# A change to a kernel

A Trainium2 kernel in Tile. Each change is traced through the code before it is run; then its result is given, and at the end why.

## The inputs

From the reference program:

~~~python
D_MODEL = 1024
BATCH = 1
SEQ = 1024
DEPTH = 2
DEC_BATCH = 8
DEC_SEQ = 1
PAST_LEN = 2048
PAGE_SIZE = 128
HEAD_DIM = 64
SELF_WIDTH = 3 * D_MODEL // 4
N_HEADS_FOX = SELF_WIDTH // HEAD_DIM
N_HEADS_DIFF = SELF_WIDTH // (2 * HEAD_DIM)
N_MEM = 256
N_HEADS_MEM = 4
MEM_WIDTH = D_MODEL - SELF_WIDTH
MEM_HEAD_DIM = MEM_WIDTH // N_HEADS_MEM
D_FF = -(-8 * D_MODEL // (3 * 256)) * 256
ROPE_THETA = 10000.0
Q_BLOCK = 128
NORM_EPS = 1e-6
NEG_INF = -1e30
N_FOX = (DEPTH + 1) // 2
N_DIFF = DEPTH // 2
FOX_IN = 3 * SELF_WIDTH + N_HEADS_FOX + MEM_WIDTH
DIFF_IN = 3 * SELF_WIDTH + MEM_WIDTH
POOL_NUM, POOL_DEN = 5, 4
FORGET_BIAS_INIT = 2.0
kernel_name = 'fox_diff_memory_hybrid_step'
~~~

The reference program's inputs, by name, type and shape:

~~~text
x_prompt: float32 [1, 1024, 1024]
x_sample: float32 [8, 1, 1024]
cache_fox_k: float32 [1, 160, 128, 12, 64]
cache_fox_v: float32 [1, 160, 128, 12, 64]
cache_fox_logf: float32 [1, 160, 128, 12]
cache_diff_k: float32 [1, 160, 128, 6, 128]
cache_diff_v: float32 [1, 160, 128, 6, 128]
cache_mem_k: float32 [2, 8, 256, 4, 64]
cache_mem_v: float32 [2, 8, 256, 4, 64]
page_table: int32 [8, 16]
mem_prompt: float32 [1, 256, 1024]
w_in_fox: float32 [1, 1024, 2572]
b_f_fox: float32 [1, 12]
w_in_diff: float32 [1, 1024, 2560]
lam_q1: float32 [1, 64]
lam_k1: float32 [1, 64]
lam_q2: float32 [1, 64]
lam_k2: float32 [1, 64]
g_subln: float32 [1, 128]
g_pre_mix: float32 [2, 1024]
g_post_mix: float32 [2, 1024]
g_pre_ffn: float32 [2, 1024]
g_post_ffn: float32 [2, 1024]
g_mem: float32 [2, 1024]
w_mem_kv: float32 [2, 1024, 512]
w_out: float32 [2, 1024, 1024]
w_gate_up: float32 [2, 1024, 5632]
w_down: float32 [2, 2816, 1024]
~~~

## The kernel

This version passes the check below. Parts that the changes do not touch are left out, as marked.

~~~python
import math
from collections import deque
from contextlib import ExitStack, nullcontext
import concourse.bass as bass
import concourse.tile as tile
from concourse import mybir
from concourse._compat import with_exitstack
F32 = mybir.dt.float32
F32R = mybir.dt.float32r
I32 = mybir.dt.int32
AF = mybir.ActivationFunctionType
ALU = mybir.AluOpType
AX = mybir.AxisListType.X
PSUM = bass.MemoryType.PSUM
D = 1024
NT = 8
NS = 8
SW = 768
DFF = 2816
NFF = DFF // 128
NPG = 16
EPS = 1e-6
# ... lines 23 to 36 stand in the diff
class Pinned:
    def __init__(self, tc):
        self.tc, self.eng, self.last, self.now = tc, tc.nc.tensor, None, 0.0
# ... lines 40 to 50 left out
    def transpose(self, out, x, ident):
        self.pin(self.eng.transpose(out, x, ident), 2 * math.prod(x.shape[1:]))
class Part:
    def __init__(self, makers, ticks):
        self.makers, self.ticks, self.left = makers, ticks, len(makers)
class Step:
    def __init__(self, tc, io, ctx):
        self.tc, self.nc, self.io, self.ctx = tc, tc.nc, io, ctx
        nc = self.nc
# ... lines 60 to 66 stand in the diff
        cp = self.const = ctx.enter_context(tc.tile_pool(name="const", bufs=1))
        self.xpool = ctx.enter_context(tc.tile_pool(name="xpool", bufs=1))
        self.dec = Tags(
            ctx.enter_context(tc.tile_pool(name="dec", bufs=1)),
# ... lines 71 to 93 stand in the diff
        self.banks = banks
        self.ps = cx.enter_context(self.tc.tile_pool(name=name, bufs=1, space=PSUM, reuse_waits="tile"))
    def b1(self, name):
        return self.bank("t", name)
    def bg(self, name):
        return self.bank("g", name)
    def b2(self, name):
        return self.bank("s2", name, 1024)
    def d3(self, name, n=768):
        return self.dec.tile([128, 792], F32, name=name, tag="d3")[:, :n]
    def hi(self, out, src):
        self.nc.scalar.activation(out, src, AF.Copy)
    def lo(self, out, src, hi, eng=None):
        (eng or self.nc.vector).tensor_tensor(out, src, hi.bitcast(F32), op=ALU.subtract)
    def wunit(self, pool, src, n, name):
        nc = self.nc
        step = pool.step
        got = []
        for i in range(0, 8, step):
            raw = pool.tile([128, step, n], F32, name=f"r_{name}{i}", tag="wraw")
            self.last_w = nc.sync.dma_start(raw, src[:, i : i + step, :]).ins
            h = pool.tile([128, step, n], F32R, name=f"h_{name}{i}", tag="whi")
# ... lines 116 to 142 stand in the diff
        for p in parts:
            m, first = len(p.makers) - 1, n - self.ahead - (1.25 if len(p.makers) > len(p.ticks) else 0.0)
            due += [(first - 1.5 * (m - i), p, make) for i, make in enumerate(p.makers)]
            self.ticks.extend((p, t) for t in p.ticks)
            n += len(p.ticks)
        self.makers.extend(sorted(due, key=lambda x: x[0]))
        self.i, self.lead, self.done = 0, lead, 0
        self.step = n / (beats - lead) if beats else 1.0
    def make(self, now):
        begun, self.made = self.made, []
        for p, m in begun:
            if next(m, 1) is None:
                self.made.append((p, m))
            else:
                p.left -= 1
        if self.makers and self.makers[0][0] <= now:
            _, p, m = self.makers.popleft()
            m = m()
            next(m)
            self.made.append((p, m))
# ... lines 163 to 165 left out
        now = (self.i - self.lead) * self.step
# ... lines 167 to 179 left out
    def rest(self, flush=False):
        while self.ticks:
            self.beat()
        while flush and self.pend:
            self.pend.popleft()()
    def mm3(self, ps, w, x, m, n, mid=None):
# ... lines 186 to 195 left out
    def gbcast(self, pool, row, name):
        t = pool.tile([128, D], F32, name=name, tag="gb")
        self.nc.sync.dma_start(t, row.broadcast_to([128, D]))
        return t
    def rstd(self, pool, ss, r, n, name, cols=1):
        nc = self.nc
        t = pool.tile([128, cols], F32, name=name, tag="st")
# ... lines 203 to 207 left out
        ss = pool.tile([128, 1], F32, name=name, tag="st")
        self.nc.scalar.activation(junk[:r], src, AF.Square, accum_out=ss[:r])
        return ss
    def norm(self, pool, h, r, g, xn, name):
        ss = self.sumsq(pool, h[:r], r, xn, f"ss_{name}")
# ... lines 213 to 224 stand in the diff
        n = THIRDS[t][2]
        return self.xpool.tile([128, 8, 2, n], F32R, name=name, tag="x" + "ABC"[t])
    def load_h(self, pool, ti, src, name):
        h = pool.tile([128, D], F32, name=name, tag="nat")
        r = self.rows(ti)
        self.nc.sync.dma_start(h[:r], src(ti))
        return h
    def finish_tile(self, pool, acc, o, ti, hsrc, hdst, g_post, g_pre, x, name):
# ... lines 233 to 238 left out
        y = pool.tile([128, D], F32, name=f"yn_{name}", tag="nat")
        ss = self.sumsq(pool, yp[:r], r, y, f"sy_{name}")
        rs = self.rstd(pool, ss[:r], r, D, f"ry_{name}")
        nc.vector.scalar_tensor_tensor(y[:r], yp[:r], rs[:r], g_post[:r], op0=ALU.mult, op1=ALU.mult)
        nc.vector.tensor_tensor(h[:r], h[:r], y[:r], op=ALU.add)
# ... lines 244 to 251 stand in the diff
            s = src[64 * e : 64 * e + 64, :n]
            same = qq[e][64 * e : 64 * e + 64, c0 : c0 + n]
# ... lines 254 to 273 left out
        rows = slice(64 * e, 64 * e + 64)
        q = slice(qb * 128, qb * 128 + 128)
        for o, k0, n in segs:
# ... lines 277 to 286 left out
        nm = pool.tile([128, 1], F32, name=f"nm_{name}", tag="sm")
# ... lines 288 to 299 left out
        p = pool.tile([128, n], F32, name=f"p_{name}", tag="pS" if n == 512 else "p")
# ... lines 301 to 303 left out
        return p
# ... lines 305 to 311 stand in the diff
        return t
    def mem_part(self, pool, qq, ql, kk, vs, e, g, dst, name):
        nc = self.nc
        name = f"{name}{e}{g}"
        got = {}
        sm = lambda n: pool.tile([128, 2], F32, name=f"{n}_{name}", tag="sm")
# ... lines 318 to 357 left out
        pe, got = {}, {}
        l = pool.tile([128, 2], F32, name=f"l_{name}", tag="sm")
        r = pool.tile([128, 2], F32, name=f"r_{name}", tag="sm")
# ... lines 361 to 373 left out
                f = pool.tile([128, 1], F32, name=f"f_{name}", tag="sm")
# ... lines 375 to 398 left out
    def decode(self, l, st):
        nc, dec, io = self.nc, self.dec, self.io
        kc, vc = (io["cache_fox_k"], io["cache_fox_v"]) if l == 0 else (io["cache_diff_k"], io["cache_diff_v"])
        kc = kc.rearrange("o n t h d -> (o n) t (h d)")
        vc = vc.rearrange("o n t h d -> (o n) t (h d)")
        t3 = lambda n: self.d3(f"{n}_{l}")
        sm = lambda n, c=1: dec.tile([128, c], F32, name=f"{n}_{l}", tag=f"ds{c}")
        s = st["s"]
        s4 = s.rearrange("p (b h g) -> p b h g", b=8, g=16)
        def page(src, b, g, name):
            if st.get("sums") and len(asked) % 3 == 2:
                t = st["sums"].tile([128, 768], F32, name=f"{name}_{l}", tag="pg")
            else:
                t = t3(name)
            with ExitStack() as cx:
                for ins in (asked[-3:-2] or []) + ([self.last_w] if self.last_w else []):
                    cx.enter_context(self.tc.issue_after(ins))
                rv = nc.sync.value_load(self.pt[0:1, b * 16 + g : b * 16 + g + 1], min_val=0, max_val=159)
            asked.append(nc.sync.dma_start(t, src[bass.ds(rv, 1)].rearrange("o t d -> (o t) d")).ins)
            return t
# ... lines 419 to 472 left out
        for x, (col, _) in zip(xm, cols):
# ... lines 474 to 477 left out
        for i, (_, sel) in enumerate(cols):
            self.pe.matmul(ob[:, i * 48 : i * 48 + 48], sel, xm[i], start=True, stop=True)
        nc.vector.tensor_copy(sc[:, : len(cols)], ob[:, : 48 * len(cols)].rearrange("p (i c) -> p i c", c=48))
# ... lines 481 to 513 stand in the diff
                    tp[:, hp * 128 : hp * 128 + 128], acc[:, hp * 128 : hp * 128 + 128], self.ident
                )
# ... lines 516 to 521 stand in the diff
        nc.vector.tensor_tensor(otf, otf, tmp, op=ALU.add)
        if l == 0:
            nc.vector.tensor_tensor(otf, otf, sc[:, 1], op=ALU.mult)
        else:
# ... lines 526 to 529 left out
            rs = self.rstd(dec, sp[:, :48], 128, 128, f"drs_{l}", 48)
            nc.vector.tensor_tensor(otf, otf, rs, op=ALU.mult)
            nc.vector.tensor_scalar(otf, otf, st["gsubcol"], None, op0=ALU.mult)
# ... lines 533 to 538 stand in the diff
        for b in range(8):
            q = t3(f"qmb{b}")
# ... lines 541 to 543 left out
            nc.vector.tensor_tensor(k, k, q[:, :256].unsqueeze(1).to_broadcast([128, 2, 256]), op=ALU.mult)
# ... lines 545 to 551 stand in the diff
        cd = dec.tile([96, 96], F32, name=f"cdm_{l}", tag="n96b")
        nc.vector.tensor_scalar(cd[:32, :32], self.ident[:32, :32], rl[:32], None, op0=ALU.mult)
# ... lines 554 to 566 left out
        late = None
        for b in range(8):
            v = t3(f"mvp{b}")[:, :512].rearrange("p (c d) -> p c d", c=2)
            nc.sync.dma_start(v, mv[b].rearrange("(c p) h d -> p c (h d)", p=128))
            for c in range(2):
                vv = v[:, c].rearrange("p (h d) -> p h d", d=64)
                nc.vector.tensor_tensor(
# ... lines 574 to 580 stand in the diff
        yield 4.0
        gather(*late)
# ... lines 583 to 585 left out
        nc, io = self.nc, self.io
# ... lines 587 to 596 left out
        for h0 in range(0, 12, 4):
# ... lines 598 to 600 left out
            lt = pool.tile([128, 512], F32, name=f"lt{h0}", tag="pS")
            wm = pool.tile([128, 512], F32, name=f"wm{h0}", tag="pS")
# ... lines 603 to 615 left out
    def small_softmax(self, dec, s, s3, nc_, snew, name):
        nc = self.nc
        sm = lambda n: dec.tile([128, 1], F32, name=f"{n}_{name}", tag="ds1")
# ... lines 619 to 625 stand in the diff
        nc.vector.tensor_reduce(m[:nc_], tp[:nc_, :128], axis=AX, op=ALU.max)
        if snew is not None:
# ... lines 628 to 651 left out
    def memory_norm(self, l, pool, st):
        nc, io = self.nc, self.io
        tg = Tags(pool.pool, pool.bufs, {"nat": "p", "gb": "u4"})
        g = self.gbcast(tg, io["g_mem"][l : l + 1], f"gm{l}")
# ... lines 656 to 666 stand in the diff
        ov = io["mem_v_prompt"][l, 0].rearrange("(t p) h d -> p t (h d)", p=128)
        def natural(c, f):
            tp = self.to_nat(f, 2, f"mn{l}{c}")
            cs = slice((c % 2) * 128, (c % 2) * 128 + 128)
            nat = st["mv"][:, :, cs] if c >= 2 else pool.tile([128, 3, 128], F32, name=f"mnat{l}{c}", tag="nt")[:, :2]
            nc.vector.tensor_copy(nat, tp[:, :2])
            nc.sync.dma_start((ok if c < 2 else ov)[:, :, cs], nat)
            return
            yield
        def block(c):
            x = st["mx"]
            if c == 0:
                kk = pool.tile([128, 4, 256], F32R, name=f"mkk{l}", tag="u4")
                st["mkk"] = [kk[:, h] for h in range(4)]
                st["mv"] = pool.tile([128, 2, 256], F32, name=f"mv{l}", tag="u4")
            w = self.wcols(wp, io["w_mem_kv"][l], c * 128, 128, f"mkv{l}{c}")
            ps = self.bg(f"mkv{l}{c}")
            self.mm3(ps, w, lambda k, j: x[k // 2][:, k % 2, j], 128, 256)
            f = pool.tile([128, 384], F32, name=f"mf{l}{c}", tag="kvf")[:, :256]
            nc.scalar.activation(f, ps[:, :256], AF.Copy)
            if c < 2:
                self.k_split(ps, 256, 0, st["mkk"][2 * c : 2 * c + 2])
            self.spawn(natural(c, f), 3.0)
            self.beat()
        return [lambda c=c: block(c) for c in range(4)]
    def fox_gates(self, w_in, wp, pool, xs, st):
        nc, io = self.nc, self.io
# ... lines 694 to 696 left out
        scr = st["c8"] = self.tc.dram_tile([12, 1024], F32, name="c8scr")
        def after(t, t0, nt, z):
# ... lines 699 to 709 left out
            nc.sync.dma_start(st["lfscr"], lfs)
# ... lines 711 to 725 stand in the diff
            if not ws:
# ... lines 727 to 734 stand in the diff
            nc.scalar.activation(e, e, AF.Exp, scale=-1.0)
            nc.vector.tensor_scalar(u, e, 1.0, None, op0=ALU.add)
# ... lines 737 to 739 left out
            nc.vector.scalar_tensor_tensor(d, d, 0.0, d, op0=ALU.is_equal, op1=ALU.add)
            nc.vector.reciprocal(d, d)
# ... lines 742 to 748 stand in the diff
        nc = self.nc
        f = pool.tile([128, 384], F32, name=f"rf_{name}", tag="kvf")
        nc.scalar.activation(f[:, :n], ps[:, :n], AF.Copy)
        sw = pool.tile([128, 384], F32, name=f"rs_{name}", tag="rsw")
# ... lines 753 to 756 left out
        c0 = THIRDS[t][0] * 128
# ... lines 758 to 761 left out
    def sample_q(self, l, w_in, wp, xs, st):
        nc, dec = self.nc, self.dec
        got = []
# ... lines 765 to 779 left out
        def rows(q):
            if l == 1:
                t = [self.d3(f"qt{l}{i}")[:8] for i in range(2)]
                c = st["rs"].unsqueeze(1)
                v = lambda a, i: a.rearrange("p (h e d) -> p h e d", e=2, d=32)[:, :, i, :]
                cos, sin = (c[:, :, i * 32 : i * 32 + 32].to_broadcast([8, 12, 32]) for i in range(2))
                nc.vector.tensor_tensor(v(t[0], 0), v(q, 0), cos, op=ALU.mult)
                nc.vector.tensor_tensor(v(t[0], 1), v(q, 1), cos, op=ALU.mult)
                nc.vector.tensor_tensor(v(t[1], 0), v(q, 1), sin, op=ALU.mult)
                nc.vector.tensor_tensor(v(t[1], 1), v(q, 0), sin, op=ALU.mult)
                nc.vector.tensor_tensor(v(q, 0), v(t[0], 0), v(t[1], 0), op=ALU.subtract)
                nc.vector.tensor_tensor(v(q, 1), v(t[0], 1), v(t[1], 1), op=ALU.add)
            nc.sync.dma_start(st["qscr"], q)
        return [lambda u=u: block(u) for u in range(6)]
# ... lines 794 to 800 stand in the diff
                cx.enter_context(tc.tile_pool(name=f"wq{l}", bufs=1, reuse_waits="tile")),
                {"wraw": 3, "whi": 3, "wlo": 3}, step=4,
# ... lines 803 to 812 stand in the diff
            ready = begin(Tags(main.pool, main.bufs, {"nat": "u4", "gb": "u4"}))
            def qkt(nm):
                return [main.tile([128, 1024], F32R, name=f"{nm}{l}{e}", tag="u4") for e in range(2)]
# ... lines 816 to 841 left out
            def mem_parts(c, r, pairs):
                vs = lambda kb, e: st["mv"][:, kb, (2 * c + e) * 64 : (2 * c + e) * 64 + 64]
                out = []
                for g in pairs:
                    for e in range(2):
                        c0 = SW + c * 128 + e * 64
                        out.append(self.mem_part(
                            main, r["qq"], r["ql"], st["mkk"][2 * c : 2 * c + 2], vs, e, g,
                            lambda i, c0=c0: st["mN"][i][:, c0 : c0 + 64], f"m{l}{c}",
                        ))
                return out
# ... lines 853 to 868 left out
            def project(hp, r, units=(0, 1, 2), thirds=(0, 1, 2)):
                for a in units:
# ... lines 871 to 878 left out
                    for t in thirds:
# ... lines 880 to 890 left out
                        else:
                            if a == 1:
                                self.k_split(src, ks(t), t0 * 128, r["kk"])
                            if src is ps:
                                f = main.tile([128, 384], F32, name=f"f{nm}", tag="kvf")
# ... lines 896 to 902 stand in the diff
                if l == 1:
                    vs = lambda kb: r["v"][:, kb]
                    def done(av, rl, name, qb):
# ... lines 906 to 908 left out
                        ss = main.tile([128, 1], F32, name=f"ss_{name}", tag="sm")
                        nc.scalar.activation(t, o, AF.Square, accum_out=ss)
                        rs = self.rstd(main, ss, 128, 128, f"rs_{name}")
                        nc.vector.scalar_tensor_tensor(o, o, rs, st["gsub"], op0=ALU.mult, op1=ALU.mult)
# ... lines 913 to 923 left out
                        rows[e] = main.tile([128, 1024], F32, name=f"bc{hp}{e}", tag="u4")
# ... lines 925 to 942 left out
            if l == 1:
# ... lines 944 to 948 left out
                gsub = st["gsub"] = main.tile([128, 128], F32, name="gsub", tag="gsub")
                nc.sync.dma_start(gsub, io["g_subln"][0:1].broadcast_to([128, 128]))
# ... lines 951 to 982 stand in the diff
            else:
                self.begin(parts(5, rs[5]), 12)
                mem_project(0, rs[6])
                self.rest()
# ... lines 987 to 994 stand in the diff
        nc, io, cp = self.nc, self.io, self.const
# ... lines 996 to 1012 left out
        rs = cp.tile([8, 64], F32, name="rs")
# ... lines 1014 to 1016 left out
        ti = THIRDS[t][0] + i
        c = slice(i * 128, i * 128 + 128)
        mn = pool.tile([128, 1024], F32, name=f"mn{l}{ti}", tag="nat")
# ... lines 1020 to 1026 left out
    def gather(self, pool, l, t, put, st, delay=0.0, step=3.0):
# ... lines 1028 to 1030 left out
    def out_proj(self, l, t, wp, x, acc):
        n = THIRDS[t][2]
        for d in range(8):
            w = self.wcols(wp, self.io["w_out"][l], d * 128, 128, f"wo{l}{t}{d}")
            ps = self.bg(f"wo{l}{t}{d}")
# ... lines 1036 to 1045 stand in the diff
        wg, wd = io["w_gate_up"][l], io["w_down"][l]
        nch = NFF // 2
        alone = len(thirds) == 1
        def gate_up(c, ts, gt):
            for j in range(2):
# ... lines 1051 to 1061 left out
                for t in ts:
                    n = THIRDS[t][2]
                    ps = self.bg(f"gu{l}{t}{f}")
# ... lines 1065 to 1071 stand in the diff
                    self.beat()
        def down(c, ts, gt):
# ... lines 1074 to 1080 left out
            for t in ts:
                n = THIRDS[t][2]
                for d in range(8):
# ... lines 1084 to 1089 left out
                    if c == 0:
                        nc.scalar.activation(acc[t](d), ps[:, :n], AF.Copy)
# ... lines 1092 to 1111 stand in the diff
        yout = lambda ti: io["y_prompt"][0, ti * 128 : ti * 128 + 128, :] if ti < 8 else io["y_sample"][:, 0, :]
        hscr = {}
        def scr(key):
            def f(ti):
                if (key, ti) not in hscr:
                    hscr[key, ti] = tc.dram_tile([self.rows(ti), D], F32, name=f"h_{key}_{ti}")
                return hscr[key, ti]
# ... lines 1119 to 1143 stand in the diff
                "qmscr": tc.dram_tile([8, 256], F32, name=f"qmscr{l}"),
                "mN": [tc.dram_tile([128, 1024], F32, name=f"mN{l}{i}") for i in range(8)],
                "vsT": cp.tile([128, 6, 8], F32, name=f"vsT{l}", tag="vsT"),
                "smT": cp.tile([128, 8, 2, 8], F32R, name=f"smT{l}", tag="smT"),
# ... lines 1148 to 1153 left out
            with ExitStack() as cx:
                self.phase(cx, f"pf{l}", FFN)
                wp = Tags(
                    cx.enter_context(tc.tile_pool(name=f"wf{l}", bufs=1, reuse_waits="tile")),
                    {"wraw": 3, "whi": 3, "wlo": 3},
                )
                pool = Tags(
                    cx.enter_context(tc.tile_pool(name=f"f{l}", bufs=1, reuse_waits="tile")),
# ... lines 1162 to 1178 left out
                    a4 = [pool.tile([128, 2, 384], F32, name=f"yo{l}{t}{i}", tag="vacc") for i in range(4)]
# ... lines 1180 to 1182 left out
                aB = sums(1)
# ... lines 1184 to 1193 stand in the diff
                def between(c):
                    if c == LATE:
                        self.settle(True)
                        for j in range(2):
                            nc.vector.tensor_copy(mC[:, :, j, 256:264], st["smT"][:, :, j].bitcast(F32))
                        aC = sums(2)
                        self.out_proj(l, 2, wp, self.cols(mC, 0, 264), aC)
                        xf[2] = self.xtile(2, f"xf{l}2")
                        self.finish(pool, aC, 2, h0, h1, gp, gq, xf[2], f"o{l}")
# ... lines 1203 to 1222 left out
            def begin(pool, l=l, done=done, io=io):
# ... lines 1224 to 1230 stand in the diff
    Step(tc, io, ctx).run()
# ... lines 1232 to 1278 left out
def kernel(**inputs):
# ... lines 1280 to 1285 left out
    arrays, io = {}, {}
    given = {n: inputs[n] for n in _INS}
    given.update(_constants())
    for name, a in given.items():
        a = _np.ascontiguousarray(a)
        arrays[f"in_{name}_dram"] = a
        io[name] = nc.dram_tensor(f"in_{name}_dram", a.shape, _mybir.dt.from_np(a.dtype), kind="ExternalInput").ap()
    for i, (name, shape) in enumerate(_OUTS):
        io[name] = nc.dram_tensor(f"out_{i}_dram", shape, F32, kind="ExternalOutput").ap()
# ... lines 1295 to 1298 left out
~~~

## The check

Each version is built for the chip and then run in the instruction-level simulator with its race detector on. The run must end, and the outputs must be finite and agree with the reference within bounds. A version can fail by a data race, a semaphore race, a deadlock, NaN or inf, wrong values, a read of memory that it has not written, or a refusal by the build. The simulator fills memory that was never written with NaN and refuses most reads of bytes that still belong to an earlier tile. Tile gives a tile its slot at its first write; tiles of one tag take their slots in the order in which the code first writes them, while other ready work may be reordered; a deadlock over slots is found when the kernel is built.

## Change 1, to the kernel above

~~~diff
--- before.py
+++ after.py
@@ -23,14 +23,17 @@
 NEG = -8e30
 LAG = (2, 2)
 AHEAD = (3, 3)
-PACE = (5.0, 2.2)
+VSHARE = (2, 100)
+PACE = ((5.0, 2.55), (6.0, 2.15))
 LATE = 10
 MIXER = {"s2": 1, "t": 4, "g": 2}
+EAGER, IDLE = -200, 400
+MIX = ("sum", "scalar", "all", "sum", "scalar")
 FFN = {"s2": 1, "t": 2, "g": 4}
 THIRDS = ((0, 3, 384), (3, 3, 384), (6, 2, 264))
 class Tags:
     def __init__(self, pool, bufs, alias=None, step=8):
-        self.pool, self.bufs, self.alias, self.step = pool, bufs, alias or {}, step
+        self.pool, self.bufs, self.alias, self.step, self.even = pool, bufs, alias or {}, step, False
     def tile(self, shape, dt, name=None, tag=None):
         tag = self.alias.get(tag, tag)
         return self.pool.tile(shape, dt, name=name, tag=tag, bufs=self.bufs.get(tag, 2))
@@ -60,7 +63,7 @@
         self.pe = Pinned(tc)
         self.n_lo = self.n_s = self.n_t = 0
         self.asked, self.last_w = [], None
-        self.tasks, self.dgen, self.pace = [], None, 0.0
+        self.tasks, self.pace = [], 0.0
         self.makers, self.ticks, self.pend, self.made = deque(), deque(), deque(), []
         self.i = self.done = self.lead = self.lag = self.ahead = 0
         self.step = 1.0
@@ -71,23 +74,27 @@
             {"s": 1, "d3": 3, "ds1": 8, "n96": 3, "ds192": 1, "sc": 1, "ot": 1, "om": 1, "st": 2},
         )
         cm = cp.tile([128, 6, 128], F32, name="cm")
-        nc.sync.dma_start(cm, io["c_mats"])
         self.ident, self.ones, self.mask, self.triinc, self.trisuf, self.m2 = (cm[:, i, :] for i in range(6))
         cs = cp.tile([96, 176], F32, name="cs")
-        nc.sync.dma_start(cs, io["c_small"])
         self.xmask, self.selpar = cs[:, :48], cs[:, 48:]
-        pt = cp.tile([1, 128], I32, name="pt")
-        nc.sync.dma_start(pt, io["page_table"].rearrange("b g -> (b g)").rearrange("(o n) -> o n", o=1))
-        self.pt = pt
-        ptc = cp.tile([128, 1], I32, name="ptc")
-        nc.sync.dma_start(ptc, io["page_table"].rearrange("b g -> (b g)").rearrange("(n o) -> n o", o=1))
-        self.ptc = ptc
+        self.pt = cp.tile([1, 128], I32, name="pt")
+        self.ptc = cp.tile([128, 1], I32, name="ptc")
+        self.bf = cp.tile([12, 1], F32, name="bf")
+        self.constants = cm, cs
         ex = cp.tile([128, 48], F32, name="ex")
         nc.vector.memset(ex, -0.5)
         self.mhalf = ex
-        bf = cp.tile([12, 1], F32, name="bf")
-        nc.sync.dma_start(bf, io["b_f_fox"].rearrange("o (h u) -> (o h) u", u=1))
-        self.bf = bf
+    def load_ident(self):
+        self.nc.sync.dma_start(self.ident, self.io["c_mats"][:, 0])
+    def load_constants(self):
+        nc, io = self.nc, self.io
+        cm, cs = self.constants
+        table = io["page_table"].rearrange("b g -> (b g)")
+        nc.sync.dma_start(cm[:, 1:], io["c_mats"][:, 1:])
+        nc.sync.dma_start(cs, io["c_small"])
+        nc.sync.dma_start(self.pt, table.rearrange("(o n) -> o n", o=1))
+        nc.sync.dma_start(self.ptc, table.rearrange("(n o) -> n o", o=1))
+        nc.sync.dma_start(self.bf, io["b_f_fox"].rearrange("o (h u) -> (o h) u", u=1))
     def bank(self, tag, name, n=512):
         return self.ps.tile([128, n], F32, name=name, tag=tag, bufs=self.banks[tag])
     def phase(self, cx, name, banks):
@@ -116,27 +123,41 @@
             self.hi(h, raw)
             l = pool.tile([128, step, n], F32R, name=f"l_{name}{i}", tag="wlo")
             self.n_lo += 1
-            self.lo(l, raw, h, nc.gpsimd if self.n_lo % 2 or step == 4 else nc.vector)
+            self.lo(l, raw, h, nc.gpsimd if self.n_lo % 2 or pool.even else nc.vector)
             got.append((h, l))
         return lambda k: tuple(a[:, k % step, :] for a in got[k // step])
     def wcols(self, pool, w, c0, n, name):
         return self.wunit(pool, w[:, c0 : c0 + n].rearrange("(k p) c -> p k c", p=128), n, name)
-    def spawn(self, gen, delay=0.0):
-        self.tasks.append([self.pe.now + delay, gen])
+    def spawn(self, gen, delay=0.0, rank=0):
+        self.tasks.append([self.pe.now + delay, gen, rank])
+    def go(self, task):
+        self.tc.cur_priority += task[2]
+        dt = next(task[1], None)
+        self.tc.cur_priority -= task[2]
+        return dt
     def serve(self):
         for task in list(self.tasks):
             while task[0] <= self.pe.now:
-                dt = next(task[1], None)
+                dt = self.go(task)
                 if dt is None:
                     self.tasks.remove(task)
                     break
                 task[0] = max(task[0], self.pe.now - 2.0) + dt
+    def complete(self, gen):
+        for task in [t for t in self.tasks if t[1] is gen]:
+            while self.go(task) is not None:
+                pass
+            self.tasks.remove(task)
     def settle(self, decode=False):
         for task in list(self.tasks):
-            if decode or task[1] is not self.dgen:
-                for _ in task[1]:
-                    pass
-                self.tasks.remove(task)
+            if decode or task[2] != IDLE:
+                self.complete(task[1])
+    def later(self, got, i, make):
+        def part():
+            if not got:
+                got.extend(make())
+            return got[i]
+        return Part([lambda: part().makers[0]()], [lambda: part().ticks[0]()])
     def begin(self, parts, beats=0, lead=4):
         assert not self.ticks and not self.makers
         n, due = 0, []
@@ -213,12 +234,13 @@
         rs = self.rstd(pool, ss[:r], r, D, f"rs_{name}")
         self.nc.vector.scalar_tensor_tensor(xn[:r], h[:r], rs[:r], g[:r], op0=ALU.mult, op1=ALU.mult)
     def to_x(self, xn, r, x, c0, name):
-        tv = self.b2(f"xt_{name}").rearrange("p (k t) -> p k t", t=128)
-        for k in range(8):
-            self.pe.transpose(tv[:, k, :r], xn[:r, k * 128 : (k + 1) * 128], self.ident[:r, :r])
-        for c, o in x(tv):
-            self.hi(o[:, :, 0, c0 : c0 + r], c[:, :, :r])
-            self.lo(o[:, :, 1, c0 : c0 + r], c[:, :, :r], o[:, :, 0, c0 : c0 + r])
+        for k0 in (0, 4):
+            tv = self.b1(f"xt_{name}{k0}").rearrange("p (k t) -> p k t", t=128)
+            for k in range(4):
+                self.pe.transpose(tv[:, k, :r], xn[:r, (k0 + k) * 128 : (k0 + k + 1) * 128], self.ident[:r, :r])
+            for c, o in x(tv, k0):
+                self.hi(o[:, :, 0, c0 : c0 + r], c[:, :, :r])
+                self.lo(o[:, :, 1, c0 : c0 + r], c[:, :, :r], o[:, :, 0, c0 : c0 + r])
     def rows(self, ti):
         return 128 if ti < 8 else 8
     def xtile(self, t, name):
@@ -244,8 +266,8 @@
         nc.sync.dma_start(hdst(ti), h[:r])
         if x is not None:
             self.norm(pool, h, r, g_pre, y, name)
-            yield 10.0
-            self.to_x(y, r, lambda tv: [(tv, x)], o, name)
+            yield 13.0
+            self.to_x(y, r, lambda tv, k0: [(tv, x[:, k0 : k0 + 4])], o, name)
     def q_split(self, src, n, c0, qq, ql):
         nc = self.nc
         for e in range(2):
@@ -305,7 +327,7 @@
     def to_keys(self, pool, tp, n, name):
         t = pool.tile([128, 512], F32, name=f"pt_{name}", tag="pt")
         self.n_t += 1
-        if self.n_t % 2:
+        if self.n_t % self.vshare == 0:
             self.nc.vector.tensor_copy(t[:, :n], tp[:, :n])
         else:
             self.nc.scalar.activation(t[:, :n], tp[:, :n], AF.Copy)
@@ -481,33 +503,7 @@
         hd = 768 // nh
         ot = dec.tile([128, 6, 8], F32, name=f"ot_{l}", tag="ot")
         heads = [slice(h * hd, h * hd + hd) for h in range(nh)]
-        share = 2
-        for b0 in range(0, 8, 2):
-            acc = [st["sums"].tile([128, 768], F32, name=f"acc{b0 + i}_{l}", tag="vacc") for i in range(2)]
-            for g in range(16):
-                for i in range(2):
-                    b, to = b0 + i, acc[i]
-                    v = page(vc, b, g, f"vp{b}_{g}")
-                    n += 1
-                    if g and n % share == 0:
-                        for h, c in enumerate(heads):
-                            nc.vector.scalar_tensor_tensor(
-                                to[:, c], v[:, c], wv[:, b, h, g : g + 1], to[:, c], op0=ALU.mult, op1=ALU.add
-                            )
-                    else:
-                        dst = v if g else to
-                        for h, c in enumerate(heads):
-                            nc.scalar.activation(dst[:, c], v[:, c], AF.Copy, scale=wv[:, b, h, g : g + 1])
-                        if g:
-                            nc.gpsimd.tensor_tensor(to, to, v, op=ALU.add)
-                    yield self.pace
-            for i in range(2):
-                nc.sync.dma_start(st["accscr"][b0 + i], acc[i])
-        yield 12.0
-        for b in range(8):
-            acc = t3(f"ac{b}")
-            nc.sync.dma_start(acc, st["accscr"][b])
-            yield 3.0
+        def total(b, acc):
             tp = self.b2(f"act{b}_{l}")
             for hp in range(6):
                 self.pe.transpose(
@@ -516,6 +512,39 @@
             nc.vector.tensor_reduce(
                 ot[:, :, b], tp[:, :768].rearrange("p (h t) -> p h t", t=128), axis=AX, op=ALU.add
             )
+        done = []
+        for b0 in range(0, 8, 2):
+            acc = [st["sums"].tile([128, 768], F32, name=f"acc{b0 + i}_{l}", tag="vacc") for i in range(2)]
+            for g in range(16):
+                for i in range(2):
+                    b, to = b0 + i, acc[i]
+                    v = page(vc, b, g, f"vp{b}_{g}")
+                    n += 1
+                    how = MIX[n % len(MIX)]
+                    if g and how == "sum":
+                        for h, c in enumerate(heads):
+                            nc.vector.scalar_tensor_tensor(
+                                to[:, c], v[:, c], wv[:, b, h, g : g + 1], to[:, c], op0=ALU.mult, op1=ALU.add
+                            )
+                    else:
+                        dst = v if g else to
+                        if how == "scalar":
+                            for h, c in enumerate(heads):
+                                nc.scalar.activation(dst[:, c], v[:, c], AF.Copy, scale=wv[:, b, h, g : g + 1])
+                        else:
+                            nc.vector.tensor_tensor(
+                                dst.rearrange("p (h d) -> p h d", d=hd), v.rearrange("p (h d) -> p h d", d=hd),
+                                wv[:, b, :, g : g + 1].to_broadcast([128, nh, hd]), op=ALU.mult,
+                            )
+                        if g:
+                            nc.gpsimd.tensor_tensor(to, to, v, op=ALU.add)
+                    yield self.pace
+                if done and g in (3, 5):
+                    total(*done.pop(0))
+            done = [(b0 + i, acc[i]) for i in range(2)]
+        yield 6.0
+        for d in done:
+            total(*d)
         otf = ot.rearrange("p h b -> p (h b)")
         tmp = sm("tmp", 48)
         nc.vector.tensor_tensor(tmp, sc[:, 0], st["vsT"].rearrange("p h b -> p (h b)"), op=ALU.mult)
@@ -533,6 +562,11 @@
         smT = st["smT"]
         self.hi(smT[:, :6, 0, :], ot)
         self.lo(smT[:, :6, 1, :], ot, smT[:, :6, 0, :])
+    def decode_memory(self, l, st):
+        nc, dec, io = self.nc, self.dec, self.io
+        t3 = lambda n: self.d3(f"{n}_{l}")
+        sm = lambda n, c=1: dec.tile([128, c], F32, name=f"{n}_{l}", tag=f"ds{c}")
+        smT = st["smT"]
         mk, mv = io["cache_mem_k"][l], io["cache_mem_v"][l]
         smem = sm("smem", 64)
         sm4 = smem.rearrange("p (b h c) -> p b h c", b=8, c=2)
@@ -545,7 +579,7 @@
             nc.vector.tensor_reduce(
                 sm4[:, b].rearrange("p h c -> p c h"), k.rearrange("p c (h d) -> p c h d", d=64), axis=AX, op=ALU.add
             )
-            yield 2.0
+            yield 5.0
         _, lsum = yield from self.small_softmax(dec, smem, smem.rearrange("p (x c) -> p x c", c=2), 32, None, f"m{l}")
         rl = sm("rlm")
         nc.vector.reciprocal(rl[:32], lsum[:32])
@@ -574,7 +608,7 @@
                     vv, vv, sm4[:, b, :, c].unsqueeze(2).to_broadcast([128, 4, 64]), op=ALU.mult
                 )
             nc.vector.tensor_tensor(v[:, 0], v[:, 0], v[:, 1], op=ALU.add)
-            yield 3.0
+            yield 7.0
             if late:
                 gather(*late)
             late = b, v
@@ -619,7 +653,7 @@
         npg = s3.shape[2]
         r = dec.tile([128, 96], F32, name=f"r_{name}", tag="n96r")
         nc.vector.tensor_reduce(r[:, :nc_], s3, axis=AX, op=ALU.max)
-        yield 6.0
+        yield 12.0
         tp = self.b1(f"smt_{name}")
         self.pe.transpose(tp[:nc_, :128], r[:, :nc_], self.ident)
         m = sm("m")
@@ -656,11 +690,12 @@
         x = st["mx"] = [pool.tile([128, 2, 2, 256], F32R, name=f"xm{l}{i}", tag="u4") for i in range(4)]
         for ti in range(2):
             h = tg.tile([128, D], F32, name=f"hm{l}{ti}", tag="nat")
-            nc.sync.dma_start(h, io["mem_prompt"][0, ti * 128 : ti * 128 + 128, :])
+            with self.tc.issue_after(self.last_x):
+                nc.sync.dma_start(h, io["mem_prompt"][0, ti * 128 : ti * 128 + 128, :])
             xn = tg.tile([128, D], F32, name=f"xnm{l}{ti}", tag="nat")
             self.norm(tg, h, 128, g, xn, f"m{l}{ti}")
             yield 8.0
-            self.to_x(xn, 128, lambda tv: [(tv[:, 2 * i : 2 * i + 2], x[i]) for i in range(4)], ti * 128, f"m{l}{ti}")
+            self.to_x(xn, 128, lambda tv, k0: [(tv[:, 2 * i : 2 * i + 2], x[k0 // 2 + i]) for i in range(2)], ti * 128, f"m{l}{ti}")
     def memory_kv(self, l, wp, pool, st):
         nc, io = self.nc, self.io
         ok = io["mem_k_prompt"][l, 0].rearrange("(t p) h d -> p t (h d)", p=128)
@@ -711,15 +746,18 @@
             yield 4.0
             cp = self.b2("cum")
             c8 = pool.tile([128, 1024], F32, name="c8", tag="p")[:12]
-            car = self.const.tile([12, 9], F32, name="car")
-            nc.vector.memset(car[:, 0:1], 0.0)
+            car = self.const.tile([12, 8], F32, name="car")
             for i in range(8):
                 o = cp[:12, i * 128 : i * 128 + 128]
                 self.pe.matmul(o, lfn[:, i, :], self.triinc, start=True, stop=True)
-                nc.vector.tensor_scalar(
-                    c8[:, i * 128 : i * 128 + 128], o, car[:, i : i + 1], -1.0, op0=ALU.add, op1=ALU.mult
-                )
-                nc.vector.tensor_tensor(car[:, i + 1 : i + 2], car[:, i : i + 1], o[:, 127:128], op=ALU.add)
+            cv = cp[:12].rearrange("p (i t) -> p i t", t=128)
+            nc.vector.memset(car[:, 0:1], 0.0)
+            for i in range(7):
+                nc.vector.tensor_tensor(car[:, i + 1 : i + 2], car[:, i : i + 1], cv[:, i, 127:128], op=ALU.subtract)
+            nc.vector.scalar_tensor_tensor(
+                c8.rearrange("p (i t) -> p i t", t=128), cv, -1.0, car.unsqueeze(2).to_broadcast([12, 8, 128]),
+                op0=ALU.mult, op1=ALU.add,
+            )
             nc.sync.dma_start(scr, c8)
         def block(t):
             t0, nt, n = THIRDS[t]
@@ -727,8 +765,8 @@
                 ws.append(self.wcols(wp, w_in, 3 * SW, 12, "wf"))
             ps = self.bg(f"f{t}")
             self.mm3(ps, ws[0], self.cols(xs[t], 0, n), 12, n)
-            tl = lambda nm: pool.tile([128, 384], F32, name=f"{nm}{t}", tag="kvf")[:12, :n]
-            z, e, u = tl("fz"), tl("fe"), tl("fu")
+            tl = lambda nm, c, tag: pool.tile([128, c], F32, name=f"{nm}{t}", tag=tag)[:12, :n]
+            z, e, u = tl("fz", 384, "kvf"), tl("fe", 512, "pS"), tl("fu", 512, "pt")
             d = pool.tile([128, 3, 128], F32, name=f"fd{t}", tag="nt").rearrange("p a b -> p (a b)")[:12, :n]
             nc.scalar.activation(z, ps[:12, :n], AF.Identity, bias=self.bf)
             nc.scalar.activation(e, z, AF.Abs)
@@ -742,7 +780,7 @@
             nc.vector.tensor_tensor(u, u, d, op=ALU.mult)
             nc.vector.tensor_tensor(u, u, e, op=ALU.mult)
             nc.vector.scalar_tensor_tensor(z, z, 0.0, u, op0=ALU.min, op1=ALU.subtract)
-            self.spawn(after(t, t0, nt, z), 12.0)
+            self.spawn(after(t, t0, nt, z), 18.0)
             self.beat()
         return [lambda t=t: block(t) for t in range(3)]
     def rope(self, pool, ps, n, t, st, name):
@@ -794,7 +832,7 @@
     def mixer(self, l, xs, st, begin):
         nc, io, tc = self.nc, self.io, self.tc
         w_in = io["w_in_fox"][0] if l == 0 else io["w_in_diff"][0]
-        self.lag, self.ahead = LAG[l], AHEAD[l]
+        self.lag, self.ahead, self.vshare = LAG[l], AHEAD[l], VSHARE[l]
         with ExitStack() as cx:
             self.phase(cx, f"pm{l}", MIXER)
             wp = Tags(
@@ -803,10 +841,10 @@
             )
             bufs = {"u4": 13, "nt": 2, "p": 2, "pS": 2, "G": 1, "tt": 1}
             if l == 1:
-                bufs = {"u4": 13, "nt": 1, "p": 3, "pS": 4, "tab0": 1, "tab1": 1, "gsub": 1, "rsw": 1}
+                bufs = {"u4": 14, "nt": 1, "p": 3, "pS": 3, "tab0": 1, "tab1": 1, "gsub": 1, "rsw": 1}
             main = Tags(
                 cx.enter_context(tc.tile_pool(name=f"at{l}", bufs=1, reuse_waits="tile")),
-                {**bufs, "kvf": 3, "pt": self.lag + 1, "sm": 16, "st": 8},
+                {**bufs, "kvf": 5 - 2 * l, "pt": 3 - l, "sm": 16, "st": 8},
             )
             off = 3 * SW + (12 if l == 0 else 0)
             ks = lambda t: THIRDS[t][2] if t < 2 else 256
@@ -896,7 +934,7 @@
                                 nc.scalar.activation(f[:, :n], ps[:, :n], AF.Copy)
                             else:
                                 f = src
-                            self.spawn(natural(a, t, hp, f, r), 4.0 if src is ps else 10.0)
+                            self.spawn(natural(a, t, hp, f, r), 4.0 if src is ps else 12.0)
                         self.beat()
             turns = (4, 0, 5, 1, 6, 2, 7, 3)
             def parts(hp, r, blocks=turns):
@@ -951,32 +989,31 @@
                 nc.vector.tensor_scalar(gsub, gsub, 1.0 - st["lam_init"], None, op0=ALU.mult)
             project(0, rs[0], thirds=(0, 1))
             ready(2)
-            self.spawn(self.memory_norm(l, main, st), 0.0)
+            norm = self.memory_norm(l, main, st)
+            self.spawn(norm)
             blocks = [lambda a=a: project(0, rs[0], (a,), (2,)) for a in (0, 1, 2)]
             if l == 0:
-                self.spawn(self.fox_bias(st["s"], main), 2.0)
                 blocks += self.fox_gates(w_in, wp, main, xs, st)
             more = self.sample_q(l, w_in, wp, xs, st)
-            kv = self.memory_kv(l, wp, main, st)
-            for i, block in enumerate(blocks):
+            kv = [lambda: self.complete(norm)] + self.memory_kv(l, wp, main, st)
+            for i, block in enumerate(blocks + kv):
                 block()
-                more[i]()
+                if len(blocks + kv) - i <= len(more):
+                    more.pop(0)()
             self.settle()
-            for i, block in enumerate(kv):
-                block()
-                if len(blocks) + i < 6:
-                    more[len(blocks) + i]()
-            self.settle()
-            self.pace = PACE[0]
-            self.dgen = self.decode(l, st)
-            self.spawn(self.dgen, 8.0)
+            if l == 0:
+                self.spawn(self.fox_bias(st["s"], main), 0.0)
+            wp.even = True
+            self.pace = PACE[l][0]
+            self.spawn(self.decode(l, st), 8.0, IDLE)
             for hp in range(5):
-                self.begin(parts(hp, rs[hp]), 36 if l == 0 else 30)
+                self.begin(parts(hp, rs[hp]), 36)
                 project(hp + 1, rs[hp + 1])
                 self.rest()
                 self.settle()
             if l == 0:
-                self.begin(parts(5, rs[5]), 24)
+                mem = []
+                self.begin(parts(5, rs[5]) + [self.later(mem, i, lambda: mem_parts(0, rs[6], range(4))) for i in range(8)], 24)
                 mem_project(0, rs[6])
                 mem_project(1, rs[7])
                 self.rest()
@@ -987,8 +1024,7 @@
                 self.begin(mem_parts(0, rs[6], range(4)), 12)
                 mem_project(1, rs[7])
                 self.rest()
-            todo = [mem_parts(c, rs[6 + c], p) for p in ((0, 1), (2, 3)) for c in range(l, 2)]
-            self.begin([x for t in todo for x in t])
+            self.begin(mem_parts(1, rs[7], range(4)))
             self.rest(True)
             self.settle()
     def lam(self, pool, st):
@@ -1036,10 +1072,10 @@
             self.mm3(ps, w, x, 128, n, self.beat)
             self.nc.scalar.activation(acc(d), ps[:, :n], AF.Copy)
             self.beat()
-    def finish(self, pool, acc, t, hsrc, hdst, gp, gq, x, nm, delay=3.0, step=5.0):
+    def finish(self, pool, acc, t, hsrc, hdst, gp, gq, x, nm, delay=3.0, step=6.5):
         t0, nt, _ = THIRDS[t]
         for i in range(nt + (t == 2)):
-            self.spawn(self.finish_tile(pool, acc, i * 128, t0 + i, hsrc, hdst, gp, gq, x, f"{nm}{t}{i}"), delay)
+            self.spawn(self.finish_tile(pool, acc, i * 128, t0 + i, hsrc, hdst, gp, gq, x, f"{nm}{t}{i}"), delay, EAGER)
             delay += step
     def ffn(self, l, thirds, wp, pool, acc, xs, between=None):
         nc, io = self.nc, self.io
@@ -1065,7 +1101,7 @@
                     self.mm3(ps, wu, self.cols(xs[t], 0, n), 128, n, self.beat)
                     sg = sgs[t]
                     nc.vector.tensor_tensor(sg[:, :n], sg[:, :n], ps[:, :n], op=ALU.mult)
-                    g = pool.tile([128, 2, n], F32R, name=f"gt{l}{t}{f}", tag=f"gt{c % 2 if alone else t}")
+                    g = pool.tile([128, 2, n], F32R, name=f"gt{l}{t}{f}", tag=f"gt{t if len(ts) > 1 else c % 2}")
                     self.hi(g[:, 0], sg[:, :n])
                     self.lo(g[:, 1], sg[:, :n], g[:, 0])
                     gt[j, t] = g
@@ -1092,20 +1128,22 @@
                     else:
                         nc.vector.tensor_tensor(acc[t](d), acc[t](d), ps[:, :n], op=ALU.add)
                     self.beat()
-        late = None
-        for c in range(nch):
-            if between:
-                between(c)
-            gt = {}
-            for ts in [(t,) for t in thirds] if c == 0 else [thirds]:
+        def turn(cs, ts, lag):
+            late = deque()
+            for c in cs:
+                if between:
+                    between(c)
+                gt = {}
                 gate_up(c, ts, gt)
-            if alone and late:
-                down(*late)
-            late = c, thirds, gt
-            if not alone:
-                down(*late)
-        if alone:
-            down(*late)
+                late.append((c, ts, gt))
+                if len(late) > lag:
+                    down(*late.popleft())
+            while late:
+                down(*late.popleft())
+        if not alone:
+            for t in thirds:
+                turn(range(2), (t,), 1)
+        turn(range(0 if alone else 2, nch), thirds, int(alone))
     def run(self):
         nc, io, tc, cp = self.nc, self.io, self.tc, self.const
         xin = lambda ti: io["x_prompt"][0, ti * 128 : ti * 128 + 128, :] if ti < 8 else io["x_sample"][:, 0, :]
@@ -1119,25 +1157,43 @@
             return f
         xs = {t: self.xtile(t, f"xi0{t}") for t in range(3)}
         def first(pool):
-            g = self.gbcast(pool, io["g_pre_mix"][0:1], "g0")
-            todo = deque()
+            todo, later, hs = deque(), [], []
+            for ti in range(9):
+                h = pool.tile([128, D], F32, name=f"hx{ti}", tag="nat")
+                hs.append(h)
+                with self.tc.issue_after(self.last_x) if ti else nullcontext():
+                    self.last_x = nc.sync.dma_start(h[: self.rows(ti)], xin(ti)).ins
+                    if ti == 0:
+                        self.load_ident()
+                    if ti == 1:
+                        g = self.gbcast(pool, io["g_pre_mix"][0:1], "g0")
+            with self.tc.issue_after(self.last_x):
+                self.load_constants()
             for ti in range(9):
                 t = min(ti // 3, 2)
-                h = self.load_h(pool, ti, xin, f"hx{ti}")
+                h = hs[ti]
                 xn = pool.tile([128, D], F32, name=f"xn{ti}", tag="nat")
                 self.norm(pool, h, self.rows(ti), g, xn, f"x{ti}")
                 todo.append(
-                    (t, (xn, self.rows(ti), lambda tv, t=t: [(tv, xs[t])], (ti - THIRDS[t][0]) * 128, f"x{ti}"))
+                    (t, (xn, self.rows(ti), lambda tv, k0, t=t: [(tv, xs[t][:, k0 : k0 + 4])],
+                         (ti - THIRDS[t][0]) * 128, f"x{ti}"))
                 )
+            def rest():
+                while todo:
+                    yield 3.0
+                    if todo:
+                        self.to_x(*todo.popleft()[1])
             def ready(t):
                 while todo and todo[0][0] <= t:
                     self.to_x(*todo.popleft()[1])
+                if t == 1 and todo and not later:
+                    later.append(1)
+                    self.spawn(rest(), 4.0)
             return ready
         begin = first
         for l in range(2):
             st = {
                 "s": self.dec.tile([128, 1536], F32, name=f"s_{l}", tag="s"),
-                "accscr": [tc.dram_tile([128, 768], F32, name=f"acc{l}_{b}") for b in range(8)],
                 "lfscr": tc.dram_tile([8, 12], F32, name=f"lfscr{l}"),
                 "qscr": tc.dram_tile([8, 768], F32, name=f"qscr{l}"),
                 "kscr": tc.dram_tile([8, 768], F32, name=f"kscr{l}"),
@@ -1184,10 +1240,11 @@
                 self.out_proj(l, 1, wp, lambda k, j: mB[j][:, k, :], aB)
                 self.settle()
                 xf[1] = self.xtile(1, f"xf{l}1")
-                self.finish(pool, aB, 1, h0, h1, gp, gq, xf[1], f"o{l}", 1.0, 3.0)
+                self.finish(pool, aB, 1, h0, h1, gp, gq, xf[1], f"o{l}", 1.0)
                 mC = self.xtile(2, f"mt{l}2")
                 self.gather(pool, l, 2, lambda j, c: mC[:, :, j, c], st, 20.0)
-                self.pace = PACE[1]
+                self.pace = PACE[l][1]
+                self.spawn(self.decode_memory(l, st), 10.0, IDLE)
                 for t in range(2):
                     a = pool.tile([128, 8, 384], F32, name=f"fa{l}{t}", tag=f"acc{t}")
                     acc[t] = lambda d, a=a: a[:, d, :]
@@ -1224,7 +1281,8 @@
                 gp = self.gbcast(pool, io["g_post_ffn"][l : l + 1], f"gr{l}")
                 gq = self.gbcast(pool, io["g_pre_mix"][l + 1 : l + 2], f"gs{l}")
                 done(2, pool, gp, gq, 2.0, 4.0)
-                return lambda t: self.settle() if t == 2 else None
+                todo = [self.settle]
+                return lambda t: todo.pop()() if t == 2 and todo else None
             xs = xn
 @with_exitstack
 def hybrid_step(ctx: ExitStack, tc: tile.TileContext, io):
~~~

### Trace

1. Inventory in diff order.
   - Constants: `VSHARE`, `PACE` per layer, `EAGER`, `IDLE`, `MIX`; `Tags.even`.
   - Init: DMAs of `cm`, `cs`, `pt`, `ptc`, `bf` move into `load_ident` and `load_constants`.
   - Tasks gain a rank; `go`, `complete` and `later` are new.
   - `to_x`: two `b1` banks (tag `t`) replace one `b2` (tag `s2`).
   - `to_keys`: copies divided by `vshare`.
   - Decode: `total` reads `acc` directly and `accscr` goes; page products follow `MIX`; the memory half becomes `decode_memory`.
   - `fox_gates`: batched cumulative sum, `car` [12, 8], tags `pS` and `pt`.
   - Mixer: `u4`, `pS`, `kvf`, `pt` counts; block order; `fox_bias` spawned later; last memory parts.
   - FFN: `turn`, `gt` tags. Run: `first` loads all nine tiles first.

2. Constants. Does anything read `ident`, `bf` or `pt` before its bytes arrive? `mixer` calls `begin(...)` before its first projection. `first` issues `load_ident()` at ti = 0 and `load_constants()` after ti = 8, ahead of any `to_x`. `cm[:, 0]` plus `cm[:, 1:]` cover all six matrices. `last_x` is set at ti = 0 before ti = 1 reads it, and before `memory_norm`. Tile orders the readers on these writes.

3. `first` slots. `nat` and `gb` alias to `u4`, 13 slots in layer 0. h0 to h8 and `g` take 10; xn0 to xn2 make 13; xn3 needs h0, last read by the norm that writes xn0. The last, xn8, needs a sixth freed slot, which h0 to h5 can give. No slot cycle. `ready(1)` spawns `rest()`, which rechecks `if todo` after its yield, and `ready(2)` drains the deque before third 2 is projected.

4. `to_x` shapes. Four transposes of 128 columns fill 512 fp32, one 2 KiB bank. For k0 = 4 the columns are (4 + k) * 128 and the target is `x[:, 4:8]`. In `memory_norm`, k0 = 0 gives x[0], x[1] and k0 = 4 gives x[2], x[3]. All eight blocks are covered.

5. Cumulative sum sign. Old: car(i+1) = car(i) + o[127], c8 = -(o + car). New: car(i+1) = car(i) - cv[127], c8 = -cv + car, with `car` now the negative. For i = 0 both give -o; for i = 7 both give minus the whole prefix. Seven updates fill columns 1 to 7 and the memset fills 0. One operand is PSUM, the other SBUF, which the Trainium skill's PSUM page allows for VectorE.

6. Decode sums. When g = 0, every `how` writes `to` from `v` outright: `sum` falls to the else branch and takes the vector product. With g > 0, `scalar` and `all` write `v` in place and GpSimd adds it in SBUF. `wv[:, b, :, g : g + 1]` is [128, nh, 1], so the broadcast to [128, nh, hd] fits. `done` holds two pairs; g = 3 pops the first and g = 5 the second, outside the `i` loop. The last pair (b = 6, 7) is handled after `yield 6.0`. All eight columns of `ot` are written before `otf` is used.

7. Lifetime of `acc`. Can four live at once? `acc` 2 and 3 are written while 0 and 1 wait for g = 3 and 5. The count of `vacc` is left out, but `a4` takes four such tiles together, so at least that many serve one set. `settle(True)` runs before `sums(2)`, so the later set finds them free.

8. Two decode generators share `d3`, 3 slots. The memory loop carries `late` over a yield: v(b-1) and v(b) live, two slots. The value loop of `decode` uses one page and consumes it before its yield: 2 + 1 = 3. A score phase holding a query tile at that time could want a fourth; whether it does, and whether it lasts into the FFN, is in omitted lines. `smT` columns 0 to 5 and 6 to 7 are written separately, and `settle(True)` finishes both before `mC` copies them.

9. `fox_bias` now runs beside the first attention parts. Could decode scores meet an unfinished bias? Old and new both finish the gates by `self.settle()` first. `decode` starts 8.0 later; where it first touches `s` is left out. Its `lt` and `wm` take tag `pS`, 2 slots, which attention's 512-wide `p` also uses. A hold of both across a yield would be a cycle if another `pS` tile were first written during it and its TensorE readers came ahead of the matmuls that free the two, since TensorE is pinned in order. Those yields are not printed, so this stays an open risk.

10. `pt` falls to 2 in layer 1 with lag 2. The copy into a third tile could wait for the matmul reading the first. That matmul does not read the third, so it can issue while the copy waits; the pop order itself is omitted. Space in layer 1: u4 +4096, pS -2048, pt -2048, net 0. Layer 0: kvf +2 * 1536 = 3072 bytes; the full total cannot be formed.

11. Block order. Layer 0: 3 + 3 + 5 = 11 blocks, six `more`; at i = 5, 6 <= 6 starts the pops and i = 10 takes the last. Layer 1: 8 blocks, pops from i = 2. `complete(norm)` precedes every `memory_kv` block, so `mx` is full.

12. `later`. Eight Parts delegate to `mem_parts(0, ..., range(4))`, 4 pairs by 2 halves = 8, indices 0 to 7. It is evaluated lazily, behind the parts of hp 5 in the queue, while `mem_project(0)` comes first in 24 beats. Layer 0's remaining `mem_parts(1)` follows both projections. Layer 1 already covers chunk 0 earlier.

13. FFN. `turn(range(2), (t,), 1)`: gate 0 to `gt0`, gate 1 to `gt1`, down 0, down 1; then t = 1 likewise; then c = 2 to 10 with both thirds. Each t gets c = 0 once, which initialises `acc`. `between` acts only at c = 10, reached once. Third 1's inputs: finish ends later (spacing 6.5, yield 13), but third 0 now runs two whole chunks before `xf[1]` is read, instead of one gate-up. That covers the extra delay.

14. Ranks. `go` shifts `cur_priority` and restores it after `next`. Tag order follows the code, TensorE is pinned and Tile keeps the dependencies between accesses, so priority alone alters no value.

15. Weighing. The printed arithmetic, indices and first writes all close. The riskiest access is the undumped `acc` read by `total`, closed by pops at g = 3 and 5 of the next pair. What remains is a slot deadlock around `pS` or `d3`, only possible and resting on unseen lines. The forecast is a pass, with deadlock as the main alternative.

Verdict before the run: it passes the check (chance of passing: 69 in 100).

### Result

The version passed the check.

## Why change 1 passed

A near version read memory that it had not written, or went out of bounds:

~~~text
RuntimeError: Attempt to read data for sbuf tensor xm10_20215 (id: 2376) accessed memory that's potentially conflicting with
  - h_f021_19881 (line 38, id: 2328)
~~~

From that version to this one (the hunks that bear on the fault; 11 others are left out):

~~~diff
--- before.py
+++ after.py
@@ -124,20 +129,28 @@
     def wcols(self, pool, w, c0, n, name):
         return self.wunit(pool, w[:, c0 : c0 + n].rearrange("(k p) c -> p k c", p=128), n, name)
-    def spawn(self, gen, delay=0.0):
-        self.tasks.append([self.pe.now + delay, gen])
+    def spawn(self, gen, delay=0.0, rank=0):
+        self.tasks.append([self.pe.now + delay, gen, rank])
+    def go(self, task):
+        self.tc.cur_priority += task[2]
+        dt = next(task[1], None)
+        self.tc.cur_priority -= task[2]
+        return dt
     def serve(self):
         for task in list(self.tasks):
             while task[0] <= self.pe.now:
-                dt = next(task[1], None)
+                dt = self.go(task)
                 if dt is None:
                     self.tasks.remove(task)
                     break
                 task[0] = max(task[0], self.pe.now - 2.0) + dt
+    def complete(self, gen):
+        for task in [t for t in self.tasks if t[1] is gen]:
+            while self.go(task) is not None:
+                pass
+            self.tasks.remove(task)
     def settle(self, decode=False):
         for task in list(self.tasks):
-            if decode or task[1] not in self.slow:
-                for _ in task[1]:
-                    pass
-                self.tasks.remove(task)
+            if decode or task[2] != IDLE:
+                self.complete(task[1])
     def later(self, got, i, make):
         def part():
@@ -976,10 +990,11 @@
             project(0, rs[0], thirds=(0, 1))
             ready(2)
-            self.spawn(self.memory_norm(l, main, st), 0.0)
+            norm = self.memory_norm(l, main, st)
+            self.spawn(norm)
             blocks = [lambda a=a: project(0, rs[0], (a,), (2,)) for a in (0, 1, 2)]
             if l == 0:
                 blocks += self.fox_gates(w_in, wp, main, xs, st)
             more = self.sample_q(l, w_in, wp, xs, st)
-            kv = self.memory_kv(l, wp, main, st)
+            kv = [lambda: self.complete(norm)] + self.memory_kv(l, wp, main, st)
             for i, block in enumerate(blocks + kv):
                 block()
~~~

The weakest place is the order of `memory_norm` and `memory_kv`. The `xm` tiles are filled only when the spawned generator reaches `to_x`, after a `yield 8.0` for each of two row tiles. `memory_kv` reads them through `x[k // 2][:, k % 2, j]`.

The passing kernel ran `self.settle()` between the first blocks and the `kv` loop. Change 1 merges both loops and drops that call. Its replacement is `kv = [lambda: self.complete(norm)] + self.memory_kv(l, wp, main, st)`, where `complete` runs the generator to its end before the first projection block.

The near version had the merged loop with plain `self.memory_kv(...)`. Layer 1 has only three blocks before `kv`; layer 0 has six. The message fits: the read of `xm10`, the first memory tile of layer 1, met bytes that `h_f021` had held. That is likely the tile loaded in `finish_tile` for layer 0's third 2, under `nat`, which the `Tags` that `mixer` passes to `begin` aliases to `u4`, the tag of `xm10`. Whether all of `xm10` or only its second 128-column half was unwritten, the message does not say.

The refusal of a read of bytes that still belong to an earlier tile is in the checker's description and fits the message. That Tile orders a read only behind writes already in the code follows from its tracking each tile's accesses as the code issues them.

On a chip. No chip run of this version is shown, and a pass in the simulator leaves that open.

The trace in hindsight. The forecast was right. Step 11 decided it: "`complete(norm)` precedes every `memory_kv` block, so `mx` is full". Its counts recompute: 11 blocks with pops from i = 5, and 8 blocks with pops from i = 2.

Step 15, however, ranks `acc` as riskiest and passes over this order.

Step 13 rests on a guess: "That covers the extra delay" has no count behind it, though `xf[1]` is also filled by spawned tasks. Steps 7, 8, 9 and 10 lean on left-out lines. The result settles these doubts for the checker: `vacc`, the three `d3` slots, `pS` beside `fox_bias`, two `pt` slots and the `xf[1]` timing.

To carry over. When a change removes a `settle()` between a spawned generator that fills tiles and the code that reads them, check that some line runs the generator to its end before the first read. Check it in the layer with the fewest blocks in between.
